# A change to a kernel

A Trainium2 kernel in raw Bass. Each change is traced through the code before it is run; then its result is given, and at the end why.

## The inputs

From the reference program:

~~~python
D_MODEL = 1024
BATCH = 1
SEQ = 1024
DEPTH = 2
DEC_BATCH = 8
DEC_SEQ = 1
PAST_LEN = 4096
PAGE_SIZE = 128
N_EVEN = (DEPTH + 1) // 2
N_ODD = DEPTH // 2
N_MEM = 256
NORM_EPS = 1e-6
RW_HD = 64
RW_W = D_MODEL // 2
RW_HEADS = RW_W // RW_HD
LORA_W = 64
LORA_A = 64
LORA_G = 128
RW_COLS = 3 * RW_W + LORA_W + LORA_A + LORA_G
RW_SPLITS = [RW_W, 2 * RW_W, 3 * RW_W, 3 * RW_W + LORA_W, 3 * RW_W + LORA_W + LORA_A]
RW_LN_EPS = RW_HD * 1e-5
LRU_W = D_MODEL // 2
LRU_BLOCKS = 8
LRU_BD = LRU_W // LRU_BLOCKS
CONV_W = 4
LRU_C = 8.0
AB_COLS = RW_COLS + 2 * LRU_W
MIX_W = RW_W + LRU_W
SB_HD = 64
SB_W = D_MODEL
SB_HEADS = SB_W // SB_HD
Q_BLOCK = 128
SB_BIAS_LO = -8.0
SB_BIAS_HI = -5.0
MEM_HEADS = 4
MEM_W = D_MODEL // 2
MEM_HD = MEM_W // MEM_HEADS
D_FF = -(-8 * D_MODEL // (3 * 256)) * 256
kernel_name = "rwkv7_rglru_stickbreak_hybrid_step"
~~~

The reference program's inputs, by name, type and shape:

~~~text
x_prompt: float32 [1, 1024, 1024]
x_sample: float32 [8, 1, 1024]
state_rwkv_wkv: float32 [1, 8, 8, 64, 64]
state_rwkv_shift: float32 [1, 8, 1792]
state_lru_h: float32 [1, 8, 512]
state_lru_conv: float32 [1, 8, 3, 512]
cache_sb_k: float32 [1, 320, 128, 16, 64]
cache_sb_v: float32 [1, 320, 128, 16, 64]
page_table: int32 [8, 32]
cache_mem_k: float32 [2, 8, 256, 4, 128]
cache_mem_v: float32 [2, 8, 256, 4, 128]
mem_prompt: float32 [1, 256, 1024]
g_mix: float32 [2, 1024]
g_mem: float32 [2, 1024]
g_memkv: float32 [2, 1024]
g_ffn: float32 [2, 1024]
wq_mem: float32 [2, 1024, 512]
wk_mem: float32 [2, 1024, 512]
wv_mem: float32 [2, 1024, 512]
wo_mem: float32 [2, 512, 1024]
qn_mem: float32 [2, 128]
kn_mem: float32 [2, 128]
w_ffn_gate: float32 [2, 1024, 2816]
w_ffn_up: float32 [2, 1024, 2816]
w_ffn_down: float32 [2, 2816, 1024]
w_in_ab: float32 [1, 1024, 2816]
mu_shift: float32 [1, 1792]
rw_w0: float32 [1, 512]
rw_w2: float32 [1, 64, 512]
rw_a0: float32 [1, 512]
rw_a2: float32 [1, 64, 512]
rw_g2: float32 [1, 128, 512]
rw_kk: float32 [1, 512]
rw_ka: float32 [1, 512]
rw_rk: float32 [1, 512]
rw_lnx_w: float32 [1, 512]
rw_lnx_b: float32 [1, 512]
lru_conv_w: float32 [1, 4, 512]
lru_conv_b: float32 [1, 512]
lru_wa: float32 [1, 8, 64, 64]
lru_ba: float32 [1, 512]
lru_wx: float32 [1, 8, 64, 64]
lru_bx: float32 [1, 512]
lru_lambda: float32 [1, 512]
w_out_ab: float32 [1, 1024, 1024]
w_qkv_sb: float32 [1, 1024, 3072]
w_out_sb: float32 [1, 1024, 1024]
sb_bias: float32 [1, 16]
~~~

## The kernel

This version passes the check below. Parts that the changes do not touch are left out, as marked.

~~~python
from contextlib import ExitStack, contextmanager
from collections import namedtuple
import numpy as np
import concourse.bass as bass
from concourse import mybir
F32 = mybir.dt.float32
F32R = mybir.dt.float32r
I32 = mybir.dt.int32
BF16 = mybir.dt.bfloat16
ALU = mybir.AluOpType
ACT = mybir.ActivationFunctionType
AX = mybir.AxisListType
ds = bass.DynSlice
P = 128
D = 1024
DT = D // P
T = 1024
TT = T // P
NS = 8
NT = T + NS
# ... lines 21 to 36 left out
MEM = 256
MH = 4
# ... lines 39 to 75 left out
    def link(ins):
        count[0] += 1
        ins.then_inc(sem, 1)
        eng.wait_ge(sem, count[0])
# ... lines 80 to 205 left out
def norm_scalar(act, s, g, ps, room, H, N, between):
    n, w = cut(N)
    for k in range(DT):
        if k >= 2:
            act.wait_ge(s.summed, k - 1)
        act.activation(room.sq[:, k % 2, :], g.X[:, k, 0:N], ACT.Square).then_inc(s.squared, 1)
    between()
    act.wait_ge(s.summed, DT)
    act.activation(room.rms[:, :], ps[0:32 * n, 6, 0:w], ACT.Sqrt, scale=1.0 / D, bias=g.epsc[0:32 * n, 0:1]).then_inc(s.rooted, 1)
    for k in range(DT):
        act.wait_ge(s.scaled, k + 1)
        act.activation(H.hi[:, k, :], room.sq[:, k % 2, :], ACT.Copy).then_inc(s.high, 1)
# ... lines 218 to 227 left out
        last = pe.matmul(ps[:, 3 + c, 0:w], g.ident[0:32 * n, 32 * c:32 * c + 1].to_broadcast([32 * n, P]), room.rms[:, :],
                         start=True, stop=True)
# ... lines 230 to 236 left out
def norm_vector(dve, s, g, ps, room, H, gains, N):
# ... lines 238 to 241 left out
    for k in range(DT + 1):
        if k < DT:
            if k >= 2:
                normed_ready(dve, s, k - 2)
            dve.scalar_tensor_tensor(room.sq[:, k % 2, :].rearrange("p (n c) -> p n c", n=n),
                                     g.X[:, k, 0:N].rearrange("p (n c) -> p n c", n=n), g.par[:, gains + k:gains + k + 1],
                                     ps[:, 3:3 + n, 0:w], ALU.mult, ALU.mult).then_inc(s.scaled, 1)
# ... lines 249 to 253 left out
def project(nc, g, ps, tiles, kt, x, takes, gains=None, split=None, reload=None, spill=None, squares=None, early=()):
    M = len(tiles)
    with ExitStack() as mem:
# ... lines 257 to 259 left out
        with phase(nc, ("w_in", 2), "w_high", "w_low", "product", "taken", "x_high", "x_low", "x_back", "early", *NORM) as (s, block):
            @block.sync
            def _(sp):
                for m in range(M):
# ... lines 264 to 268 left out
                    if m == 1 and spill is not None:
                        sp.dma_start(spill, g.X[:, :, :]).then_inc(s.spilled, 16)
# ... lines 271 to 296 left out
            def _(act):
                def high(m):
                    act.wait_ge(s.w_in[m % 2], 16 * (m // 2 + 1))
                    act.activation(W[m % 2].hi[:, :, :], raw[m % 2][:, :, :], ACT.Copy).then_inc(s.w_high, 1)
# ... lines 301 to 305 left out
                else:
                    first_two()
                    for k, tile in enumerate(split or []):
                        act.activation(x.hi[:, k, :], tile, ACT.Copy).then_inc(s.x_high, 1)
# ... lines 310 to 337 left out
def kept_in(places, after_spill=None):
    def take(act, s, m, banks):
        dst, scale = places[m]
        if m == after_spill:
            act.wait_ge(s.spilled, 16)
        act.activation(cols3(dst), banks, ACT.Copy, scale=scale).then_inc(s.taken, 1)
    return record(scalar=take, vector=nothing)
def add_to_residual(g):
    def take(dve, s, m, banks):
        dve.wait_ge(s.product, m + 1)
        dve.tensor_tensor(cols3(g.X[:, m, :]), banks, cols3(g.X[:, m, :]), ALU.add).then_inc(s.taken, 1)
# ... lines 349 to 380 left out
def ffn(nc, g, d, ps, layer, N, score=None):
# ... lines 382 to 398 left out
    with ExitStack() as mem:
# ... lines 400 to 406 left out
        if score:
# ... lines 408 to 410 left out
            Z = mem.enter_context(tensor(nc, "cache_logits", [P, 2, 512]))
        def pages_of(j):
            return range(j * STEP_PAGES, min(NPAGES, (j + 1) * STEP_PAGES)) if score else range(0)
        with phase(nc, ("w_in", 2), "w_high", "w_low", "product", "gate_taken", "hid_raw", "hid_high", "hid_low", "added",
# ... lines 415 to 426 left out
            def _(sp):
                def query(b):
                    sp.dma_start(qrows[:, b % 2, :], score.rows[b:b + 1, :].to_broadcast([P, D])).then_inc(s.q_in[b % 2], 16)
                def store(b):
                    sp.dma_start(score.logits[b], Z[:, b % 2, :]).then_inc(s.z_stored, 16)
# ... lines 432 to 460 left out
            def _(act):
                def high(j):
                    act.wait_ge(s.w_in[j % 2], 16 * (j // 2 + 1))
                    act.activation(block_of(W[j % 2].hi, j), block_of(raw[j % 2], j), ACT.Copy).then_inc(s.w_high, 1)
# ... lines 465 to 475 left out
                for j in range(NB_FFN):
# ... lines 477 to 486 left out
                    if kind == "up":
                        act.wait_ge(s.hid_raw, f + 1)
                        act.activation(hid.hi[:, f % HIDDEN, :], whole, ACT.Copy).then_inc(s.hid_high, 1)
            @block.vector
            def _(dve):
                def score_page(m):
# ... lines 493 to 503 left out
                    dve.tensor_reduce(Z[:, b % 2, PAGES - 1 - p:512:PAGES], kring[:, m % KR, :].rearrange("p (h c) -> p h c", c=HD),
                                      AX.X, ALU.add).then_inc(s.reduced, 1)
# ... lines 506 to 568 left out
LANES = 4
def samples_ahead(nc, g, d, ps, score):
# ... lines 571 to 588 left out
    with ExitStack() as mem:
# ... lines 590 to 605 left out
        with phase(nc, ("w_in", AHEAD), "used", "kept_act", "kept_dve", "turned", "made", "squared", "summed", "rooted",
# ... lines 607 to 623 left out
            def _(pool):
                pool.memset(hs[:, :, :], 0.0).then_inc(s.made, 1)
                pool.memset(hid[:, :, :], 0.0).then_inc(s.made, 1)
                pool.tensor_tensor(pick[:, :], g.ident[:, 0:NS], g.ident[:, 32:32 + NS], ALU.add).then_inc(s.made, 1)
                for n in range(2, LANES):
                    pool.wait_ge(s.made, n + 1)
                    pool.tensor_tensor(pick[:, :], pick[:, :], g.ident[:, 32 * n:32 * n + NS], ALU.add).then_inc(s.made, 1)
            @block.scalar
            def _(act):
                def norm(r):
# ... lines 634 to 637 left out
                    act.activation(rms[:, :], ps[:, 5, 0:NS], ACT.Sqrt, scale=1.0 / D, bias=g.epsc[:, 0:1]).then_inc(s.rooted, 1)
                norm(0)
                for n in range(0, NG, 2):
# ... lines 641 to 647 left out
                    act.activation(part[:, 0, 0:w], ps[:, 0, 0:w], ACT.Copy).then_inc(s.kept_act, 1)
                for half in range(2):
                    act.wait_ge(s.turned, NG - 1 + half)
                    act.activation(qrow[:, half * 512:(half + 1) * 512], ps[0:NS, 6 + half, :], ACT.Copy, scale=HD ** -0.5).then_inc(s.copied, 1)
            @block.vector
            def _(dve):
                def norm(r, gains):
# ... lines 655 to 657 left out
                    dve.tensor_tensor(sq[:, :, :], X8, rms[:, :].unsqueeze(1).to_broadcast([P, DT, NS]), ALU.mult).then_inc(s.scaled, 1)
                    dve.wait_ge(s.scaled, r + 1)
# ... lines 660 to 677 left out
            def _(pe):
# ... lines 679 to 684 left out
                def sum_up(n):
# ... lines 686 to 689 left out
                    for m in members:
                        pe.wait_ge(s.w_in[m % AHEAD], 16 * (m // AHEAD + 1))
                        for o in range(depth(m)):
                            k = blocks[m][1] + o
                            lane = k % LANES
# ... lines 695 to 698 left out
                def turn(n):
                    kind, c, w, _ = groups[n]
                    kept(pe, n)
                    if kind == "query":
                        last = pe.matmul(ps[0:NS, 6 + c // 512, :], pick[:, :], part[:, n % 2, :], start=True, stop=True)
                    else:
                        bank = {"gate": 2, "up": 3, "down": 4}[kind]
                        for o in range(w // P):
                            f = c // P + o
                            last = pe.matmul(ps[:, bank, f * NS:(f + 1) * NS], part[:, n % 2, o * P:(o + 1) * P], pick[:, :], start=True, stop=True)
                    last.then_inc(s.turned, 1)
# ... lines 710 to 750 left out
def store_shift_rows(nc, g, d, ps, big, px):
    with ExitStack() as mem:
        rows = mem.enter_context(tensor(nc, "shift_rows", [16, 5, 512], F32))
        with phase(nc, "turned", "copied", "stored") as (s, block):
# ... lines 755 to 765 left out
            def _(act):
                act.wait_ge(s.turned, 1)
                act.activation(rows[0:9, 0:3, :], ps[0:9, 0:3, :], ACT.Copy).then_inc(s.copied, 1)
                act.activation(rows[0:9, 3, 0:256], ps[0:9, 3, 0:256], ACT.Copy).then_inc(s.copied, 1)
                act.activation(rows[0:11, 4, :], ps[0:11, 4, :], ACT.Copy).then_inc(s.copied, 1)
# ... lines 771 to 779 left out
def rg_lru(nc, g, d, ps, px, gate):
    par, q = g.par, COL
    with ExitStack() as mem:
# ... lines 783 to 789 left out
        with phase(nc, "cleared", "w_in", "padded", "steps", "lam_x", "gated", "lam_exp", "lam_sum", "lam_log", "conv", "gates_a", "gates_x", "gate_sig",
# ... lines 791 to 873 left out
            def _(act):
                act.wait_ge(s.lam_x, 1)
                act.activation(lam[:, 0, :], lam[:, 5, :], ACT.Exp).then_inc(s.lam_exp, 1)
                act.wait_ge(s.lam_sum, 1)
                act.activation(lam[:, 2, :], lam[:, 1, :], ACT.Ln).then_inc(s.lam_log, 1)
                for k in range(LRU_T):
                    act.wait_ge(s.gates_a, k + 1)
                    act.activation(cols3(gr[:, k, :]), bank3(ps, 0), ACT.Sigmoid, bias=par[:, q["lru_ba"] + k:q["lru_ba"] + k + 1]).then_inc(s.gate_sig, 1)
                    act.wait_ge(s.gates_x, k + 1)
                    act.activation(cols3(gi[:, k, :]), bank3(ps, 3), ACT.Sigmoid, bias=par[:, q["lru_bx"] + k:q["lru_bx"] + k + 1]).then_inc(s.gate_sig, 1)
                act.wait_ge(s.gated, LRU_T)
                for k in range(LRU_T):
                    act.activation(xc[:, k, :], gr[:, k, :], ACT.Exp).then_inc(s.decayed, 1)
                    act.wait_ge(s.decayed, k + 1)
                    act.activation(gr[:, k, :], gr[:, k, :], ACT.Tanh, scale=-1.0).then_inc(s.tanhs, 1)
# ... lines 889 to 962 left out
def rwkv_pair(nc, g, d, ps, big, w2a, g2, kept, masks, i):
    par = g.par
    with ExitStack() as mem:
# ... lines 966 to 982 left out
        inv, prod = sb("inverse", [P, T]), sb("level_product", [P, T])
# ... lines 984 to 1003 left out
        with phase(nc, "copied", "z_made", "a_made", "sig", "dve", "cummed", "exps", "sq", "ssum", "root",
# ... lines 1005 to 1021 left out
            def _(pool):
# ... lines 1023 to 1028 left out
                for lvl in range(1, 6):
                    if lvl > 1:
                        pool.wait_ge(s.p_taken, 2 * (lvl - 1))
# ... lines 1032 to 1134 left out
            def _(act):
                w0, a0 = col[:, 0:1], col[:, 1:2]
                act.activation(vs[:, :], big[:, ds(i + 2 * RWT, 1), PAD:PAD + NT].rearrange("p a c -> p (a c)"), ACT.Copy).then_inc(s.v_copied, 1)
                act.wait_ge(s.copied, 2)
                act.wait_ge(s.z_made, 1)
                act.activation(cols3(lw[:, :]), bank3(ps, 0), ACT.Sigmoid, bias=w0).then_inc(s.sig, 1)
                act.wait_ge(s.a_made, 1)
                act.activation(cols3(a[:, :]), bank3(ps, 3), ACT.Sigmoid, bias=a0).then_inc(s.sig, 1)
# ... lines 1143 to 1145 left out
                act.activation(e_neg[:, :], cum[:, :], ACT.Exp, scale=-1.0).then_inc(s.exps, 1)
                act.activation(e_prev[:, :], e_prev[:, :], ACT.Exp).then_inc(s.exps, 1)
                act.activation(e_cum[:, :], cum[:, :], ACT.Exp).then_inc(s.exps, 1)
                act.activation(vec[:, 0, :], vec[:, 0, :], ACT.Exp).then_inc(s.exps, 1)
                act.wait_ge(s.ssum, 1)
                act.activation(tmp[:, 0:N4], ps[:, 0, 0:N4], ACT.Sqrt).then_inc(s.root, 1)
                for n in range(0, 8, 2):
                    act.wait_ge(s.turned, n + 1)
                    dst = (b_tok, a_tok, k_tok, v_tok)[n // 2]
                    act.activation(dst[:, 0:512], ps[:, n, :], ACT.Copy).then_inc(s.act_steps, 1)
                for lvl in range(1, 6):
                    for b in two:
# ... lines 1158 to 1160 left out
                        act.activation(halves(prod, b), bank(b), ACT.Copy).then_inc(s.p_taken, 1)
                for n, dst in enumerate((gt, prod, hh)):
                    for b in two:
                        act.wait_ge(s.g_made, 2 * n + b + 1)
                        to = tokm(dst)[:, :, b, :] if n == 0 else halves(dst, b)
                        act.activation(to, bank(2 * n + b), ACT.Copy).then_inc(s.g_taken, 1)
                for c in range(NC):
                    if c:
                        act.wait_ge(s.s_taken, c)
                    act.activation(S[:, 2, :], S[:, c % 2, :], ACT.Copy, scale=dend[:, c:c + 1]).then_inc(s.decayed, 1)
                act.wait_ge(s.y_made, NC)
                act.activation(tmp[:, 0:T].rearrange("p (b c) -> p b c", b=2), ps[:, 0:2, :], ACT.Copy).then_inc(s.y_taken, 1)
                act.wait_ge(s.rows_t, 1)
                act.activation(s_rows[:, :], ps[0:HD, 5, 0:P], ACT.Copy).then_inc(s.rows_c, 1)
# ... lines 1175 to 1177 left out
                act.activation(e_prev[:, 0:N4], ps[:, 5, 0:N4], ACT.Sqrt, scale=1.0 / HD, bias=g.epsc[:, 1:2]).then_inc(s.vroot, 1)
            @block.tensor
            def _(pe):
# ... lines 1181 to 1234 left out
                for lvl in range(1, 6):
# ... lines 1236 to 1242 left out
                    for b in two:
                        pe.wait_ge(s.p_taken, 2 * (lvl - 1) + b + 1)
                        pe.wait_ge(s.xt_taken, 2 * (lvl - 1) + b + 1)
                        if lvl < 5:
                            for at, cp, hp, _, tt, h in blocks(b):
                                m = slice(tt * P + h * 64, tt * P + h * 64 + 64)
                                last = pe.matmul(ps[cp, 2 + b, at], inv_t[cp, m], prod[cp, m], start=True, stop=True)
                            last.then_inc(s.x_made, 1)
                        for at, cp, hp, _, tt, h in blocks(b):
                            m = slice(tt * P + h * 64, tt * P + h * 64 + 64)
                            last = pe.matmul(ps[cp, 4 + b, at], prod[cp, m], inv_t[cp, m], start=True, stop=True)
# ... lines 1254 to 1264 left out
                for n, (l, r) in enumerate(((mak, v_tok), (inv_t, prod))):
# ... lines 1266 to 1311 left out
                pe.transpose(ps[0:HD, 5, 0:P], S[:, NC % 2, :], g.ident[:, :]).then_inc(s.rows_t, 1)
# ... lines 1313 to 1321 left out
def sample_step(dve, link, s, g, ps, s8, t8, p8, sa, vec, vs8, y):
    order = [1, 0, 2, 3, 4]
    def fill(n):
        if n >= 2:
            dve.wait_ge(s.spread_made, n - 1)
        link(dve.tensor_tensor(t8[:, n % 2, :, :], g.ident2[:, :].unsqueeze(1).to_broadcast([P, NS, HD]),
                               vec[:, order[n], :].unsqueeze(2).to_broadcast([P, NS, HD]), ALU.mult))
# ... lines 1329 to 1334 left out
    for n in range(5):
        x = spread(n)
        if n == 0:
            link(dve.tensor_tensor(p8[:, :, :], s8[:, :, :], x, ALU.mult))
            link(dve.tensor_reduce(sa[:, :], p8[:, :, :], AX.X, ALU.add))
        elif n == 1:
            link(dve.tensor_tensor(s8[:, :, :], s8[:, :, :], x, ALU.mult))
        elif n < 4:
            rows = (sa, vs8)[n - 2]
            link(dve.tensor_tensor(p8[:, :, :], x, rows[:, :].unsqueeze(2).to_broadcast([P, NS, HD]), ALU.mult))
            link(dve.tensor_tensor(s8[:, :, :], s8[:, :, :], p8[:, :, :], ALU.add))
        else:
            dve.sem_inc(s.s8_done, 1)
            link(dve.tensor_tensor(p8[:, :, :], s8[:, :, :], x, ALU.mult))
            link(dve.tensor_reduce(y[:, T:NT], p8[:, :, :], AX.X, ALU.add))
# ... lines 1350 to 1353 left out
PAIRS = MH * TT // 2
def memory_attention(nc, g, d, ps, layer):
    with ExitStack() as mem:
        Q = mem.enter_context(tensor(nc, "mem_q", [P, MH, NT]))
        with ExitStack() as inner:
            KA = inner.enter_context(tensor(nc, "cache_k", [P, NS, 2, 512]))
            mt = inner.enter_context(tensor(nc, "mem_tokens", [P, 2, D]))
            early = [(KA[:, b, :, :], d.cache_mem_k[layer, b].rearrange("(t p) h c -> p t (h c)", p=P)) for b in range(NS)]
            early += [(mt[:, :, :], d.mem_prompt[0].rearrange("(t p) c -> p t c", p=P))]
            with ExitStack() as first:
                H = parts(nc, first, "h_mem", [P, DT, NT])
                project(nc, g, ps, tiles_of(d.wq_mem[layer], DT), DT, H, kept_in([(Q[:, m, :], 1.0) for m in range(MH)]),
                        gains=COL["g_mem"] + layer * DT, early=early)
            memory_middle(nc, g, d, ps, layer, Q, KA, mt)
        with ExitStack() as inner:
            O = parts(nc, inner, "mem_out", [P, MH, NT])
            project(nc, g, ps, tiles_of(d.wo_mem[layer], MH), MH, O, add_to_residual(g), split=[Q[:, h, :] for h in range(MH)])
def memory_middle(nc, g, d, ps, layer, Q, KA, mt):
    scale = P ** -0.5
    NQ = NS * MH
    qn, gain = COL["qn_mem"] + layer, COL["g_memkv"] + layer * DT
    with ExitStack() as mem:
        def sb(name, shape):
            return mem.enter_context(tensor(nc, name, shape))
        kt, vtok, ktok = sb("mem_kt", [P, MH, MEM]), sb("mem_v", [P, 2, MH * P]), sb("mem_k", [P, 2, 512])
        W = [sb(f"mem_w{n}", [P, DT, 512]) for n in range(2)]
        VA = sb("cache_v", [P, NS, 2, 512])
        mg = sb("mem_normed", [P, DT, MEM])
        ss = sb("mem_sums", [P, 12])
        work = sb("mem_work", [P, 2, NT])
        rms = sb("q_rms", [P, NT])
        qd, prod = sb("q_diag", [P, 2, MH, P]), sb("products", [P, 2, 512])
        Z, pz, pt8 = sb("scores", [P, 2, NQ]), sb("s_probs", [NQ, MEM]), sb("s_probs_t", [P, 2, NQ])
        stat8, stat = sb("s_stats", [NQ, 4]), sb("stats", [P, 2, 6])
        junk = qd[:, :, :, :].rearrange("p n h c -> p (n h c)")
# ... lines 1389 to 1395 stand in the diff
                   "m_normed", "m_turned", "gained", "k_made", "v_made", "k_rms", "k_rstd", "k_normed", "v_taken", "k_turned", "kt_taken",
                   "stored", "diag", "s_spread", "steps", "s_scored", "z_turned", "z_shift", "z_exped", "z_normed", "p_turned", "p_taken",
                   "s_valued", "vals_taken", "s_picked", "s_out", "scored", "shift", "exped", "normed", "turned", "taken", "valued",
                   "out") as (s, block):
            @block.sync
            def _(sp):
                for n, w in enumerate((d.wk_mem, d.wv_mem)):
                    sp.dma_start(W[n][:, :, :], weight_blocks(w[layer], DT)).then_inc(s.w_in[n], 16)
                for b in range(NS):
                    sp.dma_start(VA[:, b, :, :], d.cache_mem_v[layer, b].rearrange("(t p) h c -> p t (h c)", p=P)).then_inc(s.v_in, 16)
# ... lines 1406 to 1411 left out
            def _(pool):
                pool.wait_ge(s.scaled, 3 * MH)
                pool.wait_ge(s.m_sums, 10)
                for b in range(NS):
                    if b >= 2:
                        pool.wait_ge(s.s_spread, b - 1)
                    pool.tensor_tensor(qd[:, b % 2, :, :], g.ident[:, :].unsqueeze(1).to_broadcast([P, MH, P]),
                                       Q[:, :, T + b:T + b + 1].to_broadcast([P, MH, P]), ALU.mult).then_inc(s.diag, 1)
            @block.scalar
            def _(act):
# ... lines 1422 to 1434 left out
                act.activation(ss[:, 2:4], ss[:, 0:2], ACT.Sqrt, scale=1.0 / D, bias=g.epsc[:, 0:1]).then_inc(s.m_rms, 1)
                square(2)
                square(3)
                act.wait_ge(s.summed, MH)
                act.activation(cols3(rms[:, :]), bank3(ps, 0), ACT.Sqrt, scale=1.0 / P, bias=g.epsc[:, 0:1]).then_inc(s.rooted, 1)
                for t in range(2):
                    act.wait_ge(s.k_made, t + 1)
                    for h in range(MH):
# ... lines 1443 to 1446 left out
                act.activation(ss[:, 4:12], ss[:, 4:12], ACT.Sqrt, scale=1.0 / P, bias=g.epsc[:, 0:1]).then_inc(s.k_rms, 1)
                act.wait_ge(s.k_turned, 1)
                for t in range(2):
                    act.activation(kt[:, :, t * P:(t + 1) * P], ps[:, t, :].rearrange("p (h c) -> p h c", h=MH), ACT.Copy).then_inc(s.kt_taken, 1)
                act.wait_ge(s.v_made, 2)
                act.activation(vtok[:, :, :], ps[:, 2:4, :], ACT.Copy).then_inc(s.v_taken, 1)
                def keep_out(u):
                    h, half = u // 4, u % 4 // 2
                    act.wait_ge(s.valued, u + 1)
                    act.activation(Q[:, h, half * 512:(half + 1) * 512], ps[:, 4 + half, :], ACT.Copy).then_inc(s.out, 1)
                for u in range(PAIRS + 3):
                    if u < PAIRS:
                        act.wait_ge(s.shift, u + 1)
                        if u >= 2:
                            act.wait_ge(s.turned, u - 1)
                        for o in range(2):
                            act.activation(probs(u)[:, o, :], score(u)[:, o, :], ACT.Exp, scale=scale, bias=stat[:, u % 2, 2 + o:3 + o],
# ... lines 1464 to 1478 stand in the diff
                            act.wait_ge(s.valued, u - 2)
                        act.activation(pt[:, (u - 1) % 2, :], ps[:, 2 + (u - 1) % 2, :], ACT.Copy).then_inc(s.taken, 1)
                    if u >= 3 and u % 2 == 0:
                        keep_out(u - 3)
            @block.vector
            def _(dve):
                link = linker(dve, s.steps)
                def invert(n):
                    dve.reciprocal(rms[:, n * N3:(n + 1) * N3], rms[:, n * N3:(n + 1) * N3]).then_inc(s.inverted, 1)
# ... lines 1488 to 1494 left out
                for k in range(DT):
                    dve.wait_ge(s.m_turned, k // 2 + 1)
                    dve.tensor_scalar(mg[:, k, :], ps[:, 4 + k // 2, (k % 2) * MEM:(k % 2 + 1) * MEM],
                                      g.par[:, gain + k:gain + k + 1], None, ALU.mult).then_inc(s.gained, 1)
                for n in range(3):
# ... lines 1500 to 1502 left out
                    for h in range(MH):
                        dve.wait_ge(s.spread, MH * n + h + 1)
                        dve.scalar_tensor_tensor(Q[:, h, cols], Q[:, h, cols], g.par[:, qn:qn + 1], ps[:, 4 + h, 0:N3],
                                                 ALU.mult, ALU.mult).then_inc(s.scaled, 1)
                dve.wait_ge(s.k_rms, 1)
                dve.reciprocal(ss[:, 4:12], ss[:, 4:12]).then_inc(s.k_rstd, 1)
                dve.wait_ge(s.k_rstd, 1)
                for t in range(2):
                    for h in range(MH):
                        dve.scalar_tensor_tensor(ktok[:, t, h * P:(h + 1) * P], ps[:, t, h * P:(h + 1) * P],
                                                 ss[:, 4 + 4 * t + h:5 + 4 * t + h], g.kn[:, layer, :],
# ... lines 1514 to 1520 stand in the diff
                    if u < PAIRS:
                        dve.wait_ge(s.scored, u + 1)
                        link(dve.tensor_reduce(stat[:, u % 2, 0:2], score(u), AX.X, ALU.max))
                        dve.tensor_scalar(stat[:, u % 2, 2:4], stat[:, u % 2, 0:2], -scale, None, ALU.mult).then_inc(s.shift, 1)
                    if u:
                        st = stat[:, (u - 1) % 2, :]
                        dve.wait_ge(s.exped, 2 * u)
                        link(dve.reciprocal(st[:, 4:6], st[:, 4:6]))
                        dve.tensor_tensor(probs(u - 1), probs(u - 1), st[:, 4:6].unsqueeze(2).to_broadcast([P, 2, MEM]), ALU.mult).then_inc(s.normed, 1)
                    if u < NS:
# ... lines 1531 to 1537 stand in the diff
                        link(dve.reciprocal(stat8[:, 3:4], stat8[:, 2:3]))
                        dve.tensor_scalar(pz[:, :], pz[:, :], stat8[:, 3:4], None, ALU.mult).then_inc(s.z_normed, 1)
                dve.wait_ge(s.s_picked, 1)
                dve.tensor_copy(Q[:, :, T:NT], ps[:, 6, 0:NQ].rearrange("p (h b) -> p h b", h=MH)).then_inc(s.s_out, 1)
            @block.tensor
            def _(pe):
                def spread_root(n):
                    pe.wait_ge(s.inverted, n + 1)
                    for h in range(MH):
                        if n:
                            pe.wait_ge(s.scaled, MH * (n - 1) + h + 1)
# ... lines 1549 to 1554 left out
                for h in range(MH):
                    pe.wait_ge(s.squared, h + 1)
                    for n in range(3):
                        last = pe.matmul(ps[32 * h:32 * h + 32, n, 0:N3], g.ones[:, 0:32], work[:, h % 2, n * N3:(n + 1) * N3],
                                         start=True, stop=True, skip_group_check=True)
                    last.then_inc(s.summed, 1)
                pe.wait_ge(s.m_normed, 2)
                for k in range(DT):
                    for t in range(2):
                        last = pe.transpose(ps[:, 4 + k // 2, (k % 2) * MEM + t * P:(k % 2) * MEM + (t + 1) * P],
                                            mt[:, t, k * P:(k + 1) * P], g.ident[:, :])
# ... lines 1566 to 1573 left out
                memory_rows(0, 1, s.k_made)
                spread_root(2)
                pe.wait_ge(s.w_in[1], 16)
                memory_rows(1, 0, s.v_made)
                pe.wait_ge(s.k_normed, 8)
                for t in range(2):
                    for h in range(MH):
                        last = pe.transpose(ps[:, t, h * P:(h + 1) * P], ktok[:, t, h * P:(h + 1) * P], g.ident[:, :])
                last.then_inc(s.k_turned, 1)
# ... lines 1583 to 1598 stand in the diff
                        m = 2 * (u % 4) + o
                        last = pe.matmul(score(u)[:, o, :], Q[:, h, m * P:(m + 1) * P], kt[:, h, :], start=True, stop=True)
                    last.then_inc(s.scored, 1)
                def turn(u):
                    pe.wait_ge(s.normed, u + 1)
                    if u >= 2:
                        pe.wait_ge(s.taken, u - 1)
                    else:
                        pe.wait_ge(s.v_taken, 1)
                    for a in range(2):
                        for o in range(2):
                            last = pe.transpose(ps[:, 2 + u % 2, (2 * a + o) * P:(2 * a + o + 1) * P], probs(u)[:, o, a * P:(a + 1) * P], g.ident[:, :])
                    last.then_inc(s.turned, 1)
                def values(u):
                    h, at = u // 4, u % 4
                    pe.wait_ge(s.taken, u + 1)
                    if u < 4:
                        pe.wait_ge(s.scaled, 3 * MH)
                    elif at % 2 == 0:
                        pe.wait_ge(s.out, 2 * (h - 1) + at // 2 + 1)
                    for a in range(2):
                        last = pe.matmul(ps[:, 4 + at // 2, at % 2 * 256:(at % 2 + 1) * 256], vtok[:, a, h * P:(h + 1) * P],
# ... lines 1621 to 1648 stand in the diff
                                last = pe.matmul(ps[:, 6, h * NS + 4 * r:h * NS + 4 * r + 4], prod[:, r, h * P:(h + 1) * P],
# ... lines 1650 to 1665 stand in the diff
        QK = mem.enter_context(tensor(nc, "sb_qk", [P, 2 * DT, NT]))
        V = g.X[:, :, :].rearrange("p k c -> p (k c)")[:, 0:TT * D].rearrange("p (t c) -> p t c", t=TT)
        with ExitStack() as inner:
            H = parts(nc, inner, "h_sb", [P, DT, NT])
            places = [(QK[:, m, :], HD ** -0.5 if m < DT else 1.0) for m in range(2 * DT)]
            project(nc, g, ps, tiles_of(wqkv[:, 0:2 * D], DT), DT, H, kept_in(places), gains=COL["g_mix"] + DT, spill=d.spill)
            sb_values(nc, g, d, ps, H, V)
        sb_store_keys(nc, g, d, ps, QK)
        sb_attention(nc, g, d, ps, QK, V, score.logits)
# ... lines 1675 to 1678 left out
def sb_values(nc, g, d, ps, H, V):
    QC = 256
    with ExitStack() as mem:
# ... lines 1682 to 1685 left out
        NQ = D // QC
        NG = NQ * (TT + 1)
        with phase(nc, ("w_in", 2), "w_high", "w_low", "made", "taken_act", "taken_dve", "stored") as (s, block):
            @block.sync
            def _(sp):
                for q in range(NQ):
# ... lines 1692 to 1700 left out
            def _(pool):
                for q in range(NQ):
# ... lines 1703 to 1724 left out
            def _(act):
                for q in range(NQ):
# ... lines 1727 to 1729 left out
                    act.activation(W.hi[:, :, :], raw[:, q % 2, :, :], ACT.Copy).then_inc(s.w_high, 1)
                    for n in range(q * (TT + 1), (q + 1) * (TT + 1)):
                        if n % 2 == 0:
                            act.wait_ge(s.made, n + 1)
                            act.activation(*place(n), ACT.Copy).then_inc(s.taken_act, 1)
            @block.vector
            def _(dve):
                for q in range(NQ):
# ... lines 1738 to 1772 left out
def sb_attention(nc, g, d, ps, QK, V, cache_logits):
# ... lines 1774 to 1778 left out
    turn = {}
    taker = {}
    uses = [0]
    def use_t(key):
        turn[key] = uses[0]
# ... lines 1784 to 1794 left out
    def t_bank(key):
        return T_BANK + turn[key] % 2
    with ExitStack() as mem:
# ... lines 1798 to 1803 left out
        Z, L, tri, tot = (sb(name, [P, *shape]) for name, shape in (("cache_logits", [2, 512]), ("cache_soft", [512]), ("cache_after", [512]), ("cache_total", [512])))
# ... lines 1805 to 1807 left out
        with phase(nc, "made") as (s, block):
            @block.gpsimd
            def _(pool):
# ... lines 1811 to 1815 left out
                for n in two:
                    link(pool.tensor_tensor(sel[:, n, :], g.ident[:, 32 * n:32 * n + SBH], g.ident[:, 32 * n + 64:32 * n + 64 + SBH], ALU.add))
        def z_of(n, c, h, w):
            return ps[:, 2 * ((Z_BASE[n] + c) % 2) + h, 0:w]
        with phase(nc, ("z", 2), ("z_read", 2), ("broken", 2), ("scanned", 2), ("att", 2), ("t_made", 2), ("t_free", 2), ("pv", 2),
                   "out_taken", ("z_in", 2), ("v_in", VR), "v_used",
                   "pv_kept", "dve", "cz", "cexp", "clog", "csoft", "ctot", "carg", "catt") as (s, block):
            def made(eng, key):
                eng.wait_ge(s.t_made[turn[key] % 2], turn[key] // 2 + 1)
            def taken(eng, key):
                eng.wait_ge(s.t_free[turn[key] % 2], turn[key] // 2 + 1)
            def take(ins, key):
                ins.then_inc(s.t_free[turn[key] % 2], 1)
            @block.sync
            def _(sp):
                def logits_in(b):
                    if b >= 2:
                        sp.wait_ge(s.catt, b - 1)
                    sp.dma_start(Z[:, b % 2, :], cache_logits[b]).then_inc(s.z_in[b % 2], 16)
                def value_page(m):
# ... lines 1836 to 1839 left out
                    sp.dma_start(vring[:, m % VR, :], d.cache_sb_v[0, ds(page, 1), :, :, :].rearrange("a p h c -> p (a h c)")).then_inc(s.v_in[m % VR], 16)
# ... lines 1841 to 1850 left out
            def _(dve):
                link = linker(dve, s.dve)
                def cumulate(n):
# ... lines 1854 to 1859 left out
                    for h in two:
                        dve.wait_ge(s.broken[h], n + 1)
                        back = rest[:, h, T - W:T][:, ::-1]
                        dve.tensor_tensor_scan(back, back, g.ones[:, 0:1].to_broadcast([P, W]), 1.0, ALU.mult, ALU.mult).then_inc(s.scanned[h], 1)
# ... lines 1864 to 1874 left out
                def soft_second(b):
                    dve.wait_ge(s.clog, b + 1)
                    dve.tensor_tensor(L[:, :], L[:, :], Z[:, b % 2, :], ALU.max).then_inc(s.csoft, 1)
# ... lines 1878 to 1904 left out
            def _(act):
                def read_logits(n):
                    i, tq = DUOS[n]
                    W = P * (tq + 1)
                    for c, w in chunks_of(n):
                        for h in two:
# ... lines 1911 to 1913 left out
                            act.activation(beta[:, n % 2, h, 512 * c:512 * c + w], z_of(n, c, h, w), ACT.Sigmoid,
                                           bias=g.sbb[:, 2 * i + h:2 * i + h + 1]).then_inc(s.z_read[h], 1)
# ... lines 1916 to 1923 left out
                def take_out(n):
# ... lines 1925 to 1928 left out
                    act.activation(QK[:, i, P * first:P * first + 256], ps[:, OUT, 0:256], ACT.Copy).then_inc(s.out_taken, 1)
                    act.activation(QK[:, i, P * second:P * second + 256], ps[:, OUT, 256:512], ACT.Copy).then_inc(s.out_taken, 1)
                for step in steps:
                    for _, b in planned(step, "soft"):
                        act.wait_ge(s.cz, b + 1)
                        act.activation(L[:, :], L[:, :], ACT.Exp).then_inc(s.cexp, 1)
                        act.wait_ge(s.cexp, b + 1)
                        act.activation(L[:, :], L[:, :], ACT.Ln, bias=g.ones[:, 0:1]).then_inc(s.clog, 1)
# ... lines 1937 to 1951 left out
                    for _, b in planned(step - 1, "tri"):
# ... lines 1953 to 1955 left out
                        act.activation(att[:, b % 2, 0:512], Z[:, b % 2, :], ACT.Exp).then_inc(s.catt, 1)
                    for _, b in planned(step, "column"):
                        act.wait_ge(s.v_used, (b + 1) * PAGES // 2)
                        act.activation(pvk[:, :], ps[:, PV, :], ACT.Copy).then_inc(s.pv_kept, 1)
            @block.tensor
            def _(pe):
                def free(key):
                    if turn[key] >= 2:
                        pe.wait_ge(s.t_free[turn[key] % 2], turn[key] // 2)
                def done(ins, key):
                    ins.then_inc(s.t_made[turn[key] % 2], 1)
                def logits(n):
                    i, tq = DUOS[n]
                    for c, w in chunks_of(n):
# ... lines 1970 to 1978 left out
                        if last:
                            for h in two:
                                pe.matmul(z_of(n, c, h, w)[:, w - P:w], g.blockedb[:, :], g.identb[:, :], start=False, stop=True,
                                          skip_group_check=True).then_inc(s.z[h], 1)
# ... lines 1983 to 2005 left out
                def value_pair(b, n):
# ... lines 2007 to 2011 left out
                    for o in two:
                        pe.wait_ge(s.v_in[(m + o) % VR], 16 * ((m + o) // VR + 1))
# ... lines 2014 to 2050 left out
def turn_rows(nc, g, ps, tile, out, to_prompt, to_samples):
    with phase(nc, "turned", "taken_act", "taken_dve", "stored") as (s, block):
# ... lines 2053 to 2065 left out
        def _(act):
            for n in range(0, NG, 2):
                w = P if n // 2 < TT else NS
                act.wait_ge(s.turned, n + 1)
                act.activation(out[0:w, n // 2, 0:512], ps[0:w, n % 8, :], ACT.Copy).then_inc(s.taken_act, 1)
# ... lines 2071 to 2086 left out
def program(nc, d):
# ... lines 2088 to 2090 left out
    with ctx:
        def sb(name, shape, dt=F32):
            return ctx.enter_context(tensor(nc, name, shape, dt))
        g = record(
            X=sb("residual", [P, DT, NT]), ones=sb("ones", [P, P]), ident=sb("ident", [P, P]),
# ... lines 2096 to 2100 left out
        ps = ctx.enter_context(nc.psum_tensor("ps", [P, 8, 512], F32))
# ... lines 2102 to 2134 left out
~~~

## The check

Each version is built for the chip and then run in the instruction-level simulator with its race detector on. The run must end, and the outputs must be finite and agree with the reference within bounds. A version can fail by a data race, a semaphore race, a deadlock, NaN or inf, wrong values, a read of memory that it has not written, or a refusal by the build. The simulator fills memory that was never written with NaN and refuses most reads of bytes that still belong to an earlier tile.

## Change 1, to the kernel above

~~~diff
--- before.py
+++ after.py
@@ -1389,7 +1389,7 @@
         p = work[:, 0, 0:1024].rearrange("p (n c) -> p n c", n=2)
         pt = work[:, 1, 0:1024].rearrange("p (n c) -> p n c", n=2)
         def score(u):
-            return ps[:, u % 2, :].rearrange("p (o c) -> p o c", o=2)
+            return ps[:, (0, 1, 7)[u % 3], :].rearrange("p (o c) -> p o c", o=2)
         def probs(u):
             return p[:, u % 2, :].rearrange("p (o c) -> p o c", o=2)
         with phase(nc, ("w_in", 2), "v_in", "squared", "summed", "rooted", "inverted", "spread", "scaled", "m_sums", "m_rms", "m_rstd",
@@ -1464,15 +1464,14 @@
                                            accum_out=stat[:, u % 2, 4 + o:5 + o]).then_inc(s.exped, 1)
                     if u == 11:
                         act.wait_ge(s.z_shift, 1)
-                        act.activation(pz[:, :], ps[0:NQ, 7, 0:MEM], ACT.Exp, scale=scale, bias=stat8[:, 1:2],
+                        act.activation(pz[:, :], ps[0:NQ, 6, 0:MEM], ACT.Exp, scale=scale, bias=stat8[:, 1:2],
                                        accum_out=stat8[:, 2:3]).then_inc(s.z_exped, 1)
                     if u == 13:
                         act.wait_ge(s.p_turned, 1)
-                        act.activation(pt8[:, :, :], ps[:, 7, MEM:MEM + 2 * NQ].rearrange("p (t n) -> p t n", t=2), ACT.Copy).then_inc(s.p_taken, 1)
-                    if u == 15:
-                        for r in range(2):
-                            act.wait_ge(s.s_valued, r + 1)
-                            act.activation(prod[:, r, :], ps[:, 6 + r, :], ACT.Copy).then_inc(s.vals_taken, 1)
+                        act.activation(pt8[:, :, :], ps[:, 6, MEM:MEM + 2 * NQ].rearrange("p (t n) -> p t n", t=2), ACT.Copy).then_inc(s.p_taken, 1)
+                    if u >= 15 and u < 17:
+                        act.wait_ge(s.s_valued, u - 14)
+                        act.activation(prod[:, u - 15, :], ps[:, 6, :], ACT.Copy).then_inc(s.vals_taken, 1)
                     if 1 <= u <= PAIRS:
                         act.wait_ge(s.turned, u)
                         if u >= 3:
@@ -1514,7 +1513,7 @@
                                                  ALU.mult, ALU.mult).then_inc(s.k_normed, 1)
                 def score_sample(b):
                     dve.wait_ge(s.s_spread, b + 1)
-                    link(dve.tensor_tensor(prod[:, :, :], ps[:, 6 + b % 2, :].unsqueeze(1).to_broadcast([P, 2, 512]), KA[:, b, :, :], ALU.mult))
+                    link(dve.tensor_tensor(prod[:, :, :], ps[:, 6, :].unsqueeze(1).to_broadcast([P, 2, 512]), KA[:, b, :, :], ALU.mult))
                     link(dve.tensor_reduce(Z[:, :, b * MH:(b + 1) * MH], prod[:, :, :].rearrange("p t (h c) -> p t h c", h=MH), AX.X, ALU.add))
                     dve.sem_inc(s.s_scored, 1)
                 for u in range(PAIRS + 1):
@@ -1531,7 +1530,7 @@
                         score_sample(u)
                     if u == 10:
                         dve.wait_ge(s.z_turned, 1)
-                        link(dve.tensor_reduce(stat8[:, 0:1], ps[0:NQ, 7, 0:MEM], AX.X, ALU.max))
+                        link(dve.tensor_reduce(stat8[:, 0:1], ps[0:NQ, 6, 0:MEM], AX.X, ALU.max))
                         dve.tensor_scalar(stat8[:, 1:2], stat8[:, 0:1], -scale, None, ALU.mult).then_inc(s.z_shift, 1)
                     if u == 12:
                         dve.wait_ge(s.z_exped, 1)
@@ -1583,16 +1582,18 @@
                 memory_rows(1, 1, s.v_made)
                 def spread_sample(b):
                     pe.wait_ge(s.diag, b + 1)
-                    if b >= 2:
-                        pe.wait_ge(s.s_scored, b - 1)
+                    if b:
+                        pe.wait_ge(s.s_scored, b)
                     else:
                         pe.wait_ge(s.scaled, 3 * MH)
-                    pe.matmul(ps[:, 6 + b % 2, :], g.ones[:, :], qd[:, b % 2, :, :].rearrange("p h c -> p (h c)"),
+                    pe.matmul(ps[:, 6, :], g.ones[:, :], qd[:, b % 2, :, :].rearrange("p h c -> p (h c)"),
                               start=True, stop=True).then_inc(s.s_spread, 1)
                 def scores(u):
                     h = u // 4
-                    if u >= 2:
-                        pe.wait_ge(s.exped, 2 * (u - 1))
+                    if u >= 3:
+                        pe.wait_ge(s.exped, 2 * (u - 2))
+                    elif u == 2:
+                        pe.wait_ge(s.scaled, 3 * MH)
                     else:
                         pe.wait_ge(s.kt_taken, 2)
                     for o in range(2):
@@ -1621,28 +1622,31 @@
                                          pt[:, u % 2, a * 256:(a + 1) * 256], start=a == 0, stop=a == 1)
                     last.then_inc(s.valued, 1)
                 def sample_part(u):
-                    if u + 2 < NS:
-                        spread_sample(u + 2)
+                    if u + 1 < NS:
+                        spread_sample(u + 1)
                     if u == 9:
                         pe.wait_ge(s.s_scored, NS)
                         for t in range(2):
-                            last = pe.transpose(ps[0:NQ, 7, t * P:(t + 1) * P], Z[:, t, :], g.ident[:, :])
+                            last = pe.transpose(ps[0:NQ, 6, t * P:(t + 1) * P], Z[:, t, :], g.ident[:, :])
                         last.then_inc(s.z_turned, 1)
                     if u == 13:
                         pe.wait_ge(s.z_normed, 1)
                         for t in range(2):
-                            last = pe.transpose(ps[:, 7, MEM + t * NQ:MEM + (t + 1) * NQ], pz[:, t * P:(t + 1) * P], g.ident[0:NQ, 0:NQ])
+                            last = pe.transpose(ps[:, 6, MEM + t * NQ:MEM + (t + 1) * NQ], pz[:, t * P:(t + 1) * P], g.ident[0:NQ, 0:NQ])
                         last.then_inc(s.p_turned, 1)
-                    if u == 14:
-                        pe.wait_ge(s.p_taken, 1)
-                        pe.wait_ge(s.v_in, 16 * NS)
-                        for r in range(2):
-                            for t in range(2):
-                                for lane in range(4):
-                                    last = pe.matmul(ps[32 * lane:32 * lane + 32, 6 + r, :], pt8[:, t, :], VA[:, 4 * r + lane, t, :],
-                                                     start=t == 0, stop=t == 1, skip_group_check=True)
-                            last.then_inc(s.s_valued, 1)
-                    if u == 15:
+                    if u >= 14 and u < 16:
+                        r = u - 14
+                        if r:
+                            pe.wait_ge(s.vals_taken, 1)
+                        else:
+                            pe.wait_ge(s.p_taken, 1)
+                            pe.wait_ge(s.v_in, 16 * NS)
+                        for t in range(2):
+                            for lane in range(4):
+                                last = pe.matmul(ps[32 * lane:32 * lane + 32, 6, :], pt8[:, t, :], VA[:, 4 * r + lane, t, :],
+                                                 start=t == 0, stop=t == 1, skip_group_check=True)
+                        last.then_inc(s.s_valued, 1)
+                    if u == 16:
                         pe.wait_ge(s.vals_taken, 2)
                         for h in range(MH):
                             for r in range(2):
@@ -1650,16 +1654,16 @@
                                                  g.ident[:, 16 * r + h:16 * r + h + 109:36], start=True, stop=True)
                         last.then_inc(s.s_picked, 1)
                 spread_sample(0)
-                spread_sample(1)
                 scores(0)
+                scores(1)
                 for u in range(PAIRS + 1):
-                    if u + 1 < PAIRS:
-                        scores(u + 1)
-                    if u < PAIRS:
-                        sample_part(u)
-                        turn(u)
+                    if u + 2 < PAIRS:
+                        scores(u + 2)
                     if u:
                         values(u - 1)
+                    sample_part(u)
+                    if u < PAIRS:
+                        turn(u)
 def stick_breaking(nc, g, d, ps, score):
     wqkv = d.w_qkv_sb[0]
     with ExitStack() as mem:
~~~

### Trace

1. The diff, in order.
 - `score(u)` moves from banks 0/1 by `u % 2` to banks 0, 1, 7 by `u % 3`.
 - Scalar queue: `pz` exp and `pt8` copy read bank 6, not 7; the `prod` copies split over u = 15 and u = 16, both from bank 6.
 - Vector queue: `score_sample` and the `stat8` max read bank 6.
 - PE `spread_sample` writes bank 6 and waits `s_scored` b for b ≥ 1.
 - PE `scores` waits `exped` 2(u-2) for u ≥ 3, and `scaled` 12 for u = 2.
 - PE `sample_part` prefetches one sample, uses bank 6, puts value part r at u = 14 and 15, and the pick at u = 16.
 - PE driver: two scores ahead; the order inside a trip becomes scores, values, sample_part, turn.

2. Can `scores(u)` overwrite a live bank? scores(3) takes bank 0 from u = 0. It waits `exped` 2, and each u gives two increments, so both exps of u = 0 are done. The vector maximum of u = 0 precedes its `shift`, which the exps waited for. For u = 15 the wait is 26, the exps of u = 12, bank 0 again. Three banks rotate correctly.

3. Who held bank 7 before scores(2)? The printed users are the key transposes into `4 + k // 2`, taken under `gained`, and the root spreads, read as `ps[:, 4 + h, 0:N3]` with `scaled` incremented. scores(2) waits `scaled` 12, all three spreads by four heads. scores(0) already waited `kt_taken` on the same queue. Bank 7 is free on the printed lines.

4. Is bank 6 serial for the samples? spread_sample(0) waits `scaled` 12. spread_sample(1) waits `s_scored` 1, raised by `dve.sem_inc` after `link` has waited for both vector instructions, so the read of sample 0 is complete. spread_sample(7) waits 7. The z transposes wait 8. The p transposes wait `z_normed`, which follows `z_exped`, the last read of columns 0 to 255. Part r = 0 waits `p_taken` 1, r = 1 waits `vals_taken` 1, and the pick waits `vals_taken` 2. Each reuse of bank 6 has its predecessor's reader waited for.

5. Do the first trips run with the new order? PE issues spread_sample(0), scores(0), scores(1). Trip 0: scores(2), no values, spread_sample(1) after `s_scored` 1, turn(0) after `normed` 1.
 - The vector queue at u = 0 needs `scored` 1 and `s_spread` 1, both given.
 - At u = 1 it needs `scored` 2, given by scores(1), and `exped` 2, then raises `normed` 1. Its sample then needs `s_spread` 2, given by PE trip 0.
 - PE trip 1: scores(3) on `exped` 2, then values(0) on `taken` 1. The scalar queue at u = 1 needs `shift` 2 and `turned` 1, both available.
 These trips advance.

6. A middle trip with a sample event, u = 9. PE: scores(11) needs `exped` 18, the exps of u = 8. values(8) needs `taken` 9, which the scalar queue raises at its u = 9, where no special block stands. sample_part(9) raises `z_turned`. The vector queue at u = 10 first raises `shift` 11 and `normed` 10, then takes `z_turned` and raises `z_shift`. The scalar queue at u = 11 finds `z_shift`, then raises `z_exped`. PE's values(10) waits `taken` 11, which the scalar queue raises behind this block, but `z_turned` was issued in PE trip 9, ahead of that wait, so no loop appears here.

7. Now u = 13, because values moved ahead of sample_part. Does anything on the scalar queue at 13 need sample_part(13) before `taken` 13?
 - Count of `taken`: the only printed increment in this phase is in `if 1 <= u <= PAIRS`, one per trip starting at u = 1. So trip 13 raises it to 13.
 - values(12) is issued in PE trip 13 (`values(u - 1)`) and executes `pe.wait_ge(s.taken, u + 1)`, that is 13.
 - The scalar trip 13 runs the exps, then `if u == 13: act.wait_ge(s.p_turned, 1)`, then the `pt8` copy, and only afterwards the `taken` block.
 - `p_turned` is incremented only by the transposes under `if u == 13` in `sample_part`.
 - In the new driver `values(u - 1)` stands before `sample_part(u)`, so PE waits at `taken` 13 before it can issue the p transposes.

8. Could a different path feed either wait? Before the change, trip 13 ran scores(14), sample_part(13), turn(13), values(12), so `p_turned` was issued before the `taken` 13 wait. Now the chain is: PE at values(12) needs `taken` 13; the scalar queue stands at `p_turned` 1; `p_turned` needs PE past values(12). Each engine has its own instruction stream, and the Trainium skill's PSUM page calls the ScalarE queue strict FIFO. Its TensorE page allows only weight loads to be pulled ahead of matmuls, with matmuls kept in program order; a transpose is a matmul, and the blocking wait stands on the instruction stream in any case. Neither side can pass its wait.

9. Is trip 13 actually reached, and do the other engines relieve it? PE trip 12: scores(14) needs `exped` 24, values(11) needs `taken` 12 from scalar trip 12, which has no special block, and turn(12) needs `normed` 13 from vector trip 13. That vector trip needs `scored` 14, scores(13) of PE trip 11, and `exped` 26, the exps of u = 12. All arrive. The vector queue can raise `shift` 14 and so let the scalar exps of 13 run; scores(15) asks only for `exped` 26. Nothing the vector, pool or sync queue does raises `p_turned` or `taken`.

10. Remaining places. At u = 15 the scalar queue waits `s_valued` 1, raised in PE trip 14 after values(13), which needs only `taken` 14. At u = 16 it waits `s_valued` 2 from PE trip 15, whose values(14) needs `taken` 15; that follows scalar trip 15. Part r = 1 waits `vals_taken` 1 from trip 15. These have no cycle; u = 13 is the only closed one.

11. Weighing: the bank moves and their waits hold in steps 2 to 4, and no earlier race or illegal operand shows. The cycle in steps 7 and 8 does not depend on timing and occurs in every call of `memory_middle`. The forecast is a stop with PE at `taken` 13 and the scalar queue at `p_turned` 1.

Verdict before the run: it deadlocks (chance of passing: 3 in 100).

### Result

The version deadlocked.

~~~text
DeadlockException: Deadlock detected!
simulate(): machine quiescent with 11 timeline(s) still parked — deadlock:
  Core 0: PE waits for ACT, ACT waits for PE.
  The program has branches, so an instruction said to be still to come may never run.
  Core 0: PE is stuck at I-6515 (EventSemaphore, just before kernel.py:1621): taken (Sem152) is 12 and must be >= 13. ACT I-5938 (Activation, kernel.py:1479) would add 1, but comes 2 instructions after I-5935, where ACT is stuck; 3 more instructions would add to it.
  Core 0: ACT is stuck at I-5935 (Activation, kernel.py:1471): p_turned (Sem163) is 0 and must be >= 1. PE I-6520 (Matmult, kernel.py:1635) would add 1, but comes 4 instructions after I-6515, where PE is stuck.
  Core 0: SP is stuck at I-6589 (EventSemaphore, just after kernel.py:1409): barrier_Pool_Activation_PE_DVE_SP_release (Sem97) is 0 and must be >= 1. PL I-6592 (EventSemaphore, just before kernel.py:73) would add 4, but comes 1 instruction after I-6591, where PL is st
~~~

## Trying a fix

Steps 7 and 8 found this fault: PE's `taken` 12, needing 13, is `values(12)`; ACT's `p_turned` 0, needing 1, is the `u == 13` block. The final SP line is cut. `sample_part(u)` must precede `values(u - 1)`; the driver's order is the fault.

~~~diff
--- before.py
+++ after.py
@@ -1660,7 +1660,7 @@
                     if u + 2 < PAIRS:
                         scores(u + 2)
+                    sample_part(u)
                     if u:
                         values(u - 1)
-                    sample_part(u)
                     if u < PAIRS:
                         turn(u)
~~~

In trip 13, `p_turned` now precedes the wait for `taken` 13. Its `z_normed` needs nothing from `values(12)`. The new risk is that `sample_part` waits for scalar work needing later values: `vals_taken` 1 follows `valued` 12, and `vals_taken` 2 follows `valued` 13, both already issued. Banks, counts and space stay unchanged. A race the deadlock hid remains possible, but the printed waits cover each reuse. Chance of passing: 92 in 100.

The patched version passed the check.

The run confirms the cure: the order `sample_part(u)`, `values(u - 1)`, `turn(u)` passed in the simulator, though the patched version was not run on a chip. It gives up placing `values` ahead of `sample_part`; two scores ahead and `values` before `turn` remain. "`sample_part(u)` must precede `values(u - 1)`" is too strong: moving the `pt8` copy behind scalar trip 13's `taken` block would also break the cycle.

## Why change 1 failed

The deciding rule shows in the messages: each engine stream passes its waits in program order, so two waits on two engines, each with its only producer behind the other wait, are never met. Before the change, the old loop order protected the scalar line, because sample_part(13) came ahead of values(12). A chip would hang too, since the debugging page of the Trainium skill lists unsatisfiable semaphore waits as a cause of hangs (not run there).

The trace in hindsight. The forecast of the trace was right, and steps 7 and 8 decided it.

Step 3 has one false phrase: "the key transposes into `4 + k // 2`". Those transposes read `mt`, the memory tokens, and the vector queue waits for them with `m_turned`; the key transposes read `ktok` and write banks 0 and 1. Its conclusion about bank 7 survives, though the step rests on printed lines only, with parts of the spreads left out.

The patched version keeps the bank moves of steps 2 to 4 and the scalar queue's later trips of step 10, so their absence of a fault is settled for the check, with `sample_part` ahead of `values`.

To carry over. When a change reorders calls inside one engine's software-pipelined loop, list for every special trip what the other engine waits for before its regular increment, and, where the reordered engine issues that producer, check that it still does so ahead of its own wait on the increment.
